# A change to a kernel

A Trainium2 kernel in raw Bass. Each change is traced through the code before it is run; then its result is given, and at the end why.

## The inputs

From the reference program:

~~~python
D_MODEL = 2048
BATCH = 1
SEQ = 256
DEPTH = 1
DEC_BATCH = 8
DEC_SEQ = 4
PAST_LEN = 2048
PAGE_SIZE = 128
N_HEADS = 16
N_KV_HEADS = 4
HEAD_DIM = 64
Q_GROUP = N_HEADS // N_KV_HEADS
ATTN_WIDTH = N_HEADS * HEAD_DIM
KV_WIDTH = N_KV_HEADS * HEAD_DIM
WINDOW = 128
ATTN_BLOCK = 128
ROPE_THETA = 10000.0
POOL_WINDOWS = (2, 4, 8, 16)
N_POOL_GROUPS = 4
POOL_WIDTH = D_MODEL // 2
POOL_GROUP = POOL_WIDTH // N_POOL_GROUPS
POOL_OUT_GROUP = D_MODEL // N_POOL_GROUPS
POOL_HIST = max(POOL_WINDOWS) - 1
IN_WIDTH = ATTN_WIDTH + 2 * KV_WIDTH + POOL_WIDTH + 2 * D_MODEL
PEER_HEADS = 8
N_KEYS = 128
N_EXPERTS = N_KEYS * N_KEYS
D_KEY = 256
HALF_KEY = D_KEY // 2
PEER_TOPK = 16
PEER_CHUNK = 128
ALPHA = (2.0 * DEPTH) ** 0.25
BETA = (8.0 * DEPTH) ** -0.25
LN_EPS = 1e-5
NEG_INF = -1e30
kernel_name = 'hybrid_pool_swa_peer_decode_step'
_drawn_inputs = setup_inputs
def setup_inputs(seed: int = 0) -> dict:
    key = jax.random.key(seed)
    ks = jax.random.split(key, 24)
    f32 = jnp.float32
    buf = min(WINDOW, PAST_LEN)
    nrm = lambda k, shape, scale: jax.random.normal(k, shape, f32) * scale
    return {
        'x_prompt': nrm(ks[0], (BATCH, SEQ, D_MODEL), 1.0),
        'x_sample': nrm(ks[1], (DEC_BATCH, DEC_SEQ, D_MODEL), 1.0),
        'cache_k': nrm(ks[2], (DEC_BATCH, buf, N_KV_HEADS, HEAD_DIM), 1.0),
        'cache_v': nrm(ks[3], (DEC_BATCH, buf, N_KV_HEADS, HEAD_DIM), 1.0),
        'state_pool': nrm(ks[4], (DEC_BATCH, POOL_HIST, POOL_WIDTH), 1.0),
        'w_in': nrm(ks[5], (D_MODEL, IN_WIDTH), D_MODEL ** -0.5),
        'b_in': nrm(ks[6], (IN_WIDTH,), 0.02),
        'attn_sinks': nrm(ks[7], (N_HEADS,), 0.5),
        'w_attn_br': nrm(ks[8], (ATTN_WIDTH, D_MODEL), ATTN_WIDTH ** -0.5),
        'w_pool': nrm(ks[9], (N_POOL_GROUPS, POOL_GROUP, POOL_OUT_GROUP), POOL_GROUP ** -0.5),
        'pool_scale': 1.0 + nrm(ks[10], (N_POOL_GROUPS, POOL_OUT_GROUP), 0.1),
        'w_out': nrm(ks[11], (D_MODEL, D_MODEL), BETA * D_MODEL ** -0.5),
        'ln1_g': 1.0 + nrm(ks[12], (D_MODEL,), 0.02),
        'ln1_b': nrm(ks[13], (D_MODEL,), 0.02),
        'w_query': nrm(ks[14], (D_MODEL, PEER_HEADS * D_KEY), D_MODEL ** -0.5),
        'sub_keys': nrm(ks[15], (PEER_HEADS, 2, N_KEYS, HALF_KEY), HALF_KEY ** -0.5),
        'peer_u': nrm(ks[16], (N_EXPERTS, D_MODEL), D_MODEL ** -0.5),
        'peer_v': nrm(ks[17], (N_EXPERTS, D_MODEL), BETA),
        'ln2_g': 1.0 + nrm(ks[18], (D_MODEL,), 0.02),
        'ln2_b': nrm(ks[19], (D_MODEL,), 0.02),
    }
def setup_inputs(seed=0):
    import zlib
    import numpy as np
    out = dict(_drawn_inputs(seed))
    spreads = {}
    factors = {'b_in': 2.763, 'attn_sinks': 8.0, 'ln2_g': 2.841, 'ln2_b': 2.912}
    for name, (base, spread) in spreads.items():
        noise = np.random.default_rng([zlib.crc32(name.encode()), seed]).standard_normal(out[name].shape)
        drawn = base * np.exp(spread * noise) if base else spread * noise
        out[name] = __import__('jax').numpy.asarray(drawn.astype(out[name].dtype))
    for name, factor in factors.items():
        out[name] = (out[name] * factor).astype(out[name].dtype)
    return out
~~~

## The kernel

This version passes the check below. Parts that the changes do not touch are left out, as marked.

~~~python
from contextlib import ExitStack
import numpy as np
import concourse.bass as bass
from concourse import mybir
F32 = mybir.dt.float32
F32R = mybir.dt.float32r
U32 = mybir.dt.uint32
ALU = mybir.AluOpType
ACT = mybir.ActivationFunctionType
AX_X = mybir.AxisListType.X
P = 128
D = 2048
SEQ = 256
DB, DS = 8, 4
NS = DB * DS
T = SEQ + NS
# ... lines 17 to 24 left out
PH, NK, HK, TOPK = 8, 128, 128, 16
# ... lines 26 to 29 left out
KT = D // P
HU = KT * P // 2
CH = 3
NHALF = 2 * PH
PHASES = {"u": (8, 1), "kv": (4, 1), "q": (8, 1), "gates": (32, 1), "pool": (2, 8), "attn": (8, 2),
          "out": (16, 1), "query": (16, 1), "peer_u": (128, 1), "peer_v": (128, 2)}
UNIT0, OUT0 = {}, {}
_u = _o = 0
for _name, (_n, _k) in PHASES.items():
    UNIT0[_name], OUT0[_name] = _u, _o
    _u += _n
    _o += _n * _k
UNITS = _u
ACT_EV0 = {"u": 0, "kv": 8, "q": 12, "gates": 20, "query": 52, "peer_u": 68}
DVE_EV0 = {"pool": 0, "attn": 16, "out": 32, "peer_v": 48}
SAMPLE_UNITS = 8
HEAD_UNITS = (32 - SAMPLE_UNITS) // QG
POOL_PAIRS = range(1, 8)
AFFINE = 12
BLOCKS = 16
# ... lines 50 to 55 stand in the diff
CONST = {}
_c = 0
for _name, _n in (("ident", 128), ("cos", T), ("sin", T), ("mask", 2 * WIN), ("smask", WIN + NS),
                  ("ratio", PG * 16), ("iota", 128)):
    CONST[_name] = (_c, _c + _n)
    _c += _n
CONSTS = _c
VEC = {}
_c = 0
for _name, _n in (("b_in", 52), ("scale", 16), ("sink", 16), ("ssink", 4), ("g1", 16), ("b1", 16),
                  ("g2", 16), ("b2", 16)):
# ... lines 67 to 69 left out
def const_table():
# ... lines 71 to 76 left out
    pos = np.concatenate([np.arange(SEQ), PAST + np.tile(np.arange(DS), DB)]).astype(np.float32)
# ... lines 78 to 92 left out
class Tally:
    def __init__(self, sem):
        self.sem, self.base, self.k = sem, 0, 0
    def inc(self, instruction):
        instruction.then_inc(self.sem, 1)
# ... lines 98 to 105 left out
def layer(nc, xT, w_in, w_pool, w_attn, w_out, w_query, keysT, peer_u, peer_v, vecs, consts,
# ... lines 107 to 109 left out
    with ctx:
        def sb(name, shape, dt=F32):
            return ctx.enter_context(nc.sbuf_tensor(name, shape, dt))
        def sem(name):
            return ctx.enter_context(nc.semaphore(name))
        a_dram = nc.dram_tensor("gelu_scratch", (2 * BLOCKS, P, 4 * T), F32, kind="Internal").ap()
        g_dram = nc.dram_tensor("gate_scratch", (BLOCKS, P, WITH, 8 * TG), F32, kind="Internal").ap()
        raw = sb("raw", [P, 2, KT * P])
        wh = sb("w_hi", [P, 2, KT * P], F32R)
        wl = sb("w_lo", [P, 2, KT * P], F32R)
        R = sb("R", [P, KT, T])
        ah = sb("a_hi", [P, KT, T], F32R)
        al = sb("a_lo", [P, KT, T], F32R)
        vec = sb("vec", [P, VECS])
        cst = sb("cst", [P, CONSTS])
        ones = sb("ones", [P, P])
# ... lines 126 to 132 left out
        bh = sb("b_hi", [P, KT, TW], F32R)
        bl = sb("b_lo", [P, KT, TW], F32R)
        head = 2 * 4 * T + 2 * 2 * 8 * T
        with (nc.sbuf_tensor("arena_head", [P, head], F32),
              nc.sbuf_tensor("onehots", [P, 2, 3, TOKS, P], F32R) as OH):
            pass
        F = sb("F", [P, (212863 - 4 * (6 * KT * P + 3 * KT * T + 2 * KT * TW + VECS + CONSTS + P)) // 4 - 64])
        def carve(off, *shape):
            n = int(np.prod(shape))
            assert off + n <= F.shape[1], (off, shape, F.shape)
            ap = F[:, off:off + n]
            names = "abcd"[:len(shape)]
            if len(shape) > 1:
                ap = ap.rearrange(f"p ({' '.join(names)}) -> p {' '.join(names)}",
# ... lines 147 to 152 stand in the diff
        for _ in range(2):
            t1, o = carve(o, 2, 16 + SEQ)
            t2, o = carve(o, 2, DB, 20)
            PT.append((t1, t2))
        PD, o = carve(o, 2, T)
        SIN = GG[:, 20:24, :].rearrange("p a t -> p (a t)").rearrange("p (a n) -> p a n", a=8)
        UOUT = GG[:, 30, 0:8 * NS]
        HOUT = GG[:, 31, 0:8 * HIST]
        QK = R[:, 0:8, :]
        K2 = R[:, 8:10, :]
        V2 = R[:, 10:12, :]
        KK = R[:, 10:12, :]
        RT = [R[:, 12:16, :], None]
        QD = R[:, 12:16, :].rearrange("p a t -> p (a t)")[:, 0:2 * DB * 64].rearrange(
            "p (h b n) -> p h b n", h=2, b=DB)
        RT[1], _ = carve(o_front + 8 * (16 + SEQ) + 8 * DB * 20, 4, T)
        KC, o = carve(o_front, 2, DB, P)
        VC, o = carve(o, DB, KW)
        CS, o2 = carve(o_front + 2 * DB * P + DB * KW, 4, P)
# ... lines 172 to 204 left out
        ps = ctx.enter_context(nc.psum_tensor("ps", [P, 8, 512], F32))
        SB4 = ps[:, 2:6, :]
        TB = ps[:, 6, :]
        OB = ps[:, 7, :]
        SUM, SUMSQ = ps[:, 2, 0:T], ps[:, 5, 0:T]
        LNP = (OB[:, 0:T], ps[:, 2, 0:T])
        TMP, RSTD = ps[:, 5, 0:T], TB[:, 0:T]
        HO = (OB[:, 0:256], OB[:, 256:512])
        ident = cst[:, CONST["ident"][0]:CONST["ident"][1]]
        def C(name):
            return cst[:, CONST[name][0]:CONST[name][1]]
        def V(name):
            return vec[:, VEC[name][0]:VEC[name][1]]
        loaded = [sem(f"half_loaded_{n}") for n in range(4)]
# ... lines 219 to 225 stand in the diff
            sem(n) for n in ("consts_in", "caches_in", "state_in", "keys_in", "x_again"))
        d_split, k_rope, q_rope = sem("pooled_split"), sem("k_rotated"), sem("q_rotated")
        q_side = sem("sample_q_side_by_side")
        dve = sem("dve_order")
        v_turned, v_copied = sem("v_turned"), sem("v_copied")
        sc_cache, sc_copied, sc_turned = sem("s_cache_scores"), sem("s_scores_copied"), sem("s_scores_turned")
        s_sm, s_exp, s_prob = sem("s_shifted"), sem("s_exp"), sem("s_probs")
        s_pt, s_ptc, s_pv, s_oh, s_ol = (sem(n) for n in (
            "s_probs_turned", "s_probs_copied", "s_pv", "s_o_hi", "s_o_lo"))
        h_q, h_scores, h_sm, h_exp, h_prob = (sem(n) for n in (
            "h_q_staged", "h_scores", "h_shifted", "h_exp", "h_probs"))
        h_pt, h_ptc, h_pv, h_oh, h_ol = (sem(n) for n in (
            "h_probs_turned", "h_probs_copied", "h_pv", "h_o_hi", "h_o_lo"))
        ln_pe, ln_dve, n_aff, n_hi, n_lo = (sem(n) for n in (
            "ln_pe", "ln_dve", "ln_scaled", "h_hi", "h_lo"))
        n_full, y_affine = sem("h_ready"), sem("y_affine_by_dve")
        ln_mean, ln_pcentred = sem("ln_mean"), sem("ln_centred_by_pool")
        ln_centred, ln_var, ln_sqrt, y_normed = (sem(n) for n in (
            "ln_centred", "ln_variance", "ln_sqrt", "y_normed"))
        shifted, squared, sq_added = sem("r_shifted"), sem("r_squared"), sem("square_added")
        gr_hi, gr_lo, gb_hi, gb_lo = (sem(n) for n in ("gr_hi", "gr_lo", "g_b_hi", "g_b_lo"))
        q_normed = sem("query_normed")
        sc_ev = sem("key_scores_copied")
        r_pe, r_exp_in, r_exp, r_idx = (sem(n) for n in (
            "route_pe", "route_shifted", "route_exp", "route_choices"))
        oh_ready, g_ev, g_stored = sem("onehots_ready"), sem("gates_evicted"), sem("gates_stored")
        a_stored = [sem("gelu_stored_0"), sem("gelu_stored_1")]
        blk_in = [sem("block_in_0"), sem("block_in_1")]
        act_ready, y_init = sem("gated_ready"), sem("y_init")
# ... lines 255 to 260 stand in the diff
            shape = list(a.shape)
            shape[axis] = n
            return a.broadcast_to(shape)
        def block_piece(sp, b, s, n, i=None):
            if n < 2:
                dst, src = AB[:, s, 4 * n:4 * n + 4, :].rearrange("p e t -> p (e t)"), \
                    a_dram[bass.ds(2 * b + n, 1)].rearrange("a p n -> p (a n)")
            else:
                w = slice(0, 5) if n == 2 else slice(5, WITH)
                dst, src = GB[:, s, w, :], g_dram[bass.ds(b, 1), :, w, :].rearrange("a p w n -> p (a w) n")
            if n == 0 and i is not None:
                sp.wait_ge(act_ready, 8 * (2 * i + s + 1))
                for m in range(2):
                    sp.wait_ge(a_stored[m], 16 * (2 * i + s + 3) + 1)
            sp.dma_start(dst, src).then_inc(blk_in[s], 16)
        def gate_bank(j, t):
            return ps[:, 2 + 2 * (j % 2) + t // 2, 256 * (t % 2):256 * (t % 2) + 256].rearrange(
                "p (s e) -> p s e", s=2)
        def own_rows(t, odd):
            return t[64 * odd:64 * odd + 64, 8:16, SEQ:T].rearrange("p (a n) t -> p a n t", a=2)
        def own_cols(odd):
            return OB[64 * odd:64 * odd + 64, :].rearrange("p (a g n t) -> p a g n t", a=2, g=2, n=QG)[:, :, odd]
        def o_tiles(t, m, c):
            return t[:, 8:16, c * P:c * P + P].rearrange("p (a b) t -> p a b t", a=2)[
                :, :, bass.ds(m, 1), :].rearrange("p a b t -> p a (b t)")
        def norm_first(ve, own, link, n, done, take):
            def centre(e):
                ve.wait_ge(ev_dve, done + e + 1)
                ve.scalar_tensor_tensor(out=R[:, e, :], in0=TB[:, 0:T], scalar=-float(KT // 2), in1=R[:, e, :],
                                        op0=ALU.mult, op1=ALU.add).then_inc(shifted, 1)
            def add_sum(e):
                ve.wait_ge(shifted, KT * n + e + 1)
                if e == 0:
                    marks["sum"] = own.inc(ve.tensor_copy(SUM, R[:, e, :]))
                    return
                ve.wait_ge(dve, marks["sum"])
                if e < KT - 1:
                    marks["sum"] = own.inc(ve.tensor_tensor(SUM, SUM, R[:, e, :], ALU.add))
                else:
                    ve.tensor_tensor(SUMF, SUM, R[:, e, :], ALU.add).then_inc(ln_dve, 1)
# ... lines 301 to 313 left out
                    ve.scalar_tensor_tensor(out=bl[:, e, 0:T], in0=R[:, e, :], scalar=V("g1")[:, e:e + 1],
                                            in1=bh[:, e, 0:T].bitcast(F32), op0=ALU.mult, op1=ALU.subtract)\
# ... lines 316 to 323 left out
            ve.tensor_tensor(FIRST, R[:, 0, :], R[:, 1, :], ALU.add).then_inc(ln_dve, 1)
# ... lines 325 to 339 left out
        def norm_tile(act, n, e):
# ... lines 341 to 343 left out
            act.activation(SQ[:, e % 2], R[:, e, :], ACT.Square).then_inc(squared, 1)
            if n == 0:
                act.activation(bh[:, e, 0:T], R[:, e, :], ACT.Copy, scale=V("g1")[:, e:e + 1]).then_inc(gr_hi, 1)
# ... lines 347 to 360 left out
        def norm_last(ve):
            by_pool = [2 * p + j for p in POOL_PAIRS for j in range(2)]
            own_tiles = [e for e in range(KT) if e not in by_pool]
            def affine(e):
                ve.wait_ge(n_aff, KT + e + 1)
                ve.tensor_scalar(R[:, e, :], R[:, e, :], V("g2")[:, e:e + 1], V("b2")[:, e:e + 1],
                                 ALU.mult, ALU.add).then_inc(y_affine, 1)
            for e in own_tiles:
                ve.tensor_tensor(R[:, e, :], R[:, e, :], LNP[0], ALU.subtract).then_inc(ln_centred, 1)
            for e in range(KT):
# ... lines 371 to 374 left out
                ve.tensor_tensor(R[:, e, :], R[:, e, :], RSTD, ALU.mult).then_inc(n_aff, 1)
# ... lines 376 to 379 left out
        def norm_pool(pool):
            pool.wait_ge(ln_mean, 2)
            for p in POOL_PAIRS:
                r = R[:, 2 * p:2 * p + 2, :]
                pool.tensor_tensor(r, r, bc(MEAN, 1, 2), ALU.subtract).then_inc(ln_pcentred, 1)
# ... lines 385 to 387 left out
        def norm_c(pe, n):
            pe.wait_ge(ln_dve, 3 * n + 1)
            pe.matmul(TB[:, 0:T], ones[:, :], FIRST, start=True, stop=True).then_inc(ln_pe, 1)
        def norm_sums(pe, n):
            for k, total in enumerate((SUMF, SQF)):
                pe.wait_ge(ln_dve, 3 * n + 2 + k)
                pe.matmul(LNP[k], ones[:, :], total, start=True, stop=True).then_inc(ln_pe, 1)
        def values(pe, c, probs):
            for g in range(KVH):
                r = slice(64 * (g % 2), 64 * (g % 2) + 64)
                out = HO[c][r, P * (g // 2):P * (g // 2) + P]
                for kb, pr in enumerate(probs):
                    last = pe.matmul(out, VN[:, kb, g * HD:g * HD + HD], pr[:, g, :],
                                     start=(kb == 0), stop=(kb == len(probs) - 1))
            return last
        @block.sync
        def _(sp):
            def load(src, u0, i, j):
                for h in range(2):
                    sp.wait_ge(lo_ready, 2 * (u0 + j) + h - 3 + i * 4)
                    sp.dma_start(raw[:, j % 2, h * HU:h * HU + HU], src[:, h * HU:h * HU + HU])\
                        .then_inc(loaded[2 * (j % 2) + h], 16)
            def stream(src, u0, n, first=0):
# ... lines 411 to 428 stand in the diff
            sp.dma_start(KC, kcT).then_inc(caches_in, 16)
            sp.dma_start(VC, vc).then_inc(caches_in, 16)
            stream(w_in, 24, 28, first=24)
            for n in range(2):
                load(w_pool[n], UNIT0["pool"], 0, n)
            stream(w_attn, UNIT0["attn"], 8)
            sp.wait_ge(h_pv, 2 * QG)
            sp.wait_ge(kv_stored, 32)
            sp.dma_start(R[:, :, :], xT).then_inc(x_again, 16)
            stream(w_out, UNIT0["out"], 8)
            sp.wait_ge(ev_dve, DVE_EV0["attn"] + KT)
            sp.dma_start(SK, keysT).then_inc(keys_in, 16)
            stream(w_out, UNIT0["out"] + 8, 8, first=8)
            stream(w_query, UNIT0["query"], 16)
            stream(peer_u, UNIT0["peer_u"], (BLOCKS - 1) * 8)
            sp.wait_ge(g_stored, 64 * WITH + 65)
            for n in range(2):
                sp.wait_ge(a_stored[n], 33)
            for j in range(8):
                load(peer_u[(BLOCKS - 1) * 8 + j], UNIT0["peer_u"] + (BLOCKS - 1) * 8, 0, j)
                block_piece(sp, j // 4, j // 4, j % 4)
            with sp.Fori(0, BLOCKS // 2 - 1) as i:
                for s in range(2):
                    for j in range(8):
                        load(peer_v[16 * i + 8 * s + j], UNIT0["peer_v"] + 8 * s, 8 * i, j)
                        if j < 4:
                            block_piece(sp, 2 * i + s + 2, s, j, i)
            stream(peer_v, UNIT0["peer_v"] + 112, 16, first=112)
            for e in range(0, KT, 2):
                if e < AFFINE:
                    sp.wait_ge(y_normed, e + 2)
                else:
                    sp.wait_ge(y_affine, e + 2 - AFFINE)
                sp.dma_start(yT[:, e:e + 2, :], R[:, e:e + 2, :]).then_inc(stored, 16)
            sp.wait_ge(stored, 16 * (3 + KT // 2))
        @block.gpsimd
        def _(pool):
            def lower_half(j, h, mark):
                pool.wait_ge(hi_ready, mark)
                s = slice(h * HU, h * HU + HU)
                pool.tensor_tensor(wl[:, j, s], raw[:, j, s], wh[:, j, s].bitcast(F32),
                                   ALU.subtract).then_inc(lo_ready, 1)
# ... lines 471 to 479 stand in the diff
        @block.scalar
        def _(act):
            def hi(phase, i, j):
                units, per = PHASES[phase]
# ... lines 484 to 490 stand in the diff
                act.wait_ge(outs_done, OUT0[phase] + n + 2)
            def units(phase, n, first, body, step=2):
                with act.Fori(0, n // step) as i:
                    for j in range(step):
                        hi(phase, first + step * i, j)
                        body(first + step * i, j)
# ... lines 497 to 530 stand in the diff
                               bias=V("b_in")[:, bass.ds(8 + i + j, 1)]).then_inc(ev_act, 1)
            def ev_q(i, j):
                wait_out("q", i + j)
                act.activation(R[:, bass.ds(i + j, 1), :], ps[:, j:j + 1, 0:T], ACT.Identity,
                               bias=V("b_in")[:, bass.ds(12 + i + j, 1)]).then_inc(ev_act, 1)
            def ev_gate(i, j):
                wait_out("gates", i + j)
                act.activation(GG[:, bass.ds(i + j, 1), :], ps[:, j % 2:j % 2 + 1, 0:T], ACT.Sigmoid,
                               bias=V("b_in")[:, bass.ds(20 + i + j, 1)]).then_inc(ev_act, 1)
            act.wait_ge(u_rows, 2)
            act.dma_start(uT, HOUT.rearrange("p (a s) -> p a s", a=8)).then_inc(u_stored, 16)
            act.dma_start(us, UOUT.rearrange("p (a b s) -> p a b s", a=8, b=DB)).then_inc(u_stored, 16)
            units("kv", 4, 0, ev_kv)
            units("q", 8, 0, ev_q)
# ... lines 545 to 548 left out
            for j in range(SAMPLE_UNITS):
                if j == 0:
                    act.wait_ge(v_turned, 1)
                    act.wait_ge(d_split, PG)
                    act.activation(VN, TB.rearrange("p (a b) -> p a b", a=2), ACT.Copy).then_inc(v_copied, 1)
                    act.activation(VS[0:NS, :], OB[0:NS, 0:KW], ACT.Copy).then_inc(v_copied, 1)
                if j == 3:
                    act.wait_ge(sc_cache, 1)
                    act.activation(CS, ps[:, 2, :].rearrange("p (a b) -> p a b", a=4), ACT.Copy)\
# ... lines 558 to 562 left out
                if j == 6:
                    act.wait_ge(s_pt, 1)
                    act.activation(CS, TB.rearrange("p (a b) -> p a b", a=4), ACT.Copy).then_inc(s_ptc, 1)
                    act.activation(SM[0:NS, 0:2, :].rearrange("p a b -> p (a b)"),
                                   ps[0:NS, 2, :], ACT.Copy).then_inc(s_ptc, 1)
                hi("gates", 0, j)
                if j == 7:
                    act.wait_ge(s_pv, 1)
                    for odd in range(2):
                        act.activation(own_rows(bh, odd), own_cols(odd), ACT.Copy).then_inc(s_oh, 1)
# ... lines 573 to 577 left out
            with act.Fori(0, QG) as m:
                first = SAMPLE_UNITS + HEAD_UNITS * m
                for j in range(HEAD_UNITS):
# ... lines 581 to 587 left out
                    if j in (3, 4, 5):
# ... lines 589 to 591 left out
                        act.activation(dst, TB.rearrange("p (a b) -> p a b", a=4), ACT.Copy).then_inc(h_ptc, 1)
# ... lines 593 to 611 left out
            def ev_query(l):
                act.wait_ge(q_normed, l + 1)
                act.activation(QT[:, l % 2, :], QT[:, l % 2, :], ACT.Identity, scale=-1.0,
                               bias=gb[:, l % 2, 1:2]).then_inc(ev_act, 1)
                g, b = V("g1")[:, l:l + 1], V("b1")[:, l:l + 1]
                act.wait_ge(n_aff, l + 1)
                act.activation(ah[:, l, :], R[:, l, :], ACT.Identity, scale=g, bias=b).then_inc(n_hi, 1)
                act.wait_ge(n_hi, l + 1)
                act.activation(R[:, l, :], R[:, l, :], ACT.Identity, scale=g, bias=b).then_inc(n_full, 1)
# ... lines 621 to 624 left out
            def ev_peer(i, j):
# ... lines 626 to 628 left out
                act.activation(ST[:, j // 4, j % 4, :], ps[:, j % 2, 0:T], ACT.Gelu).then_inc(ev_act, 1)
            def store_half(i, half):
                act.wait_ge(ev_act, ACT_EV0["peer_u"] + 8 * i + 4 * half + 4)
# ... lines 632 to 640 left out
            def peer_block(i, w=None):
                for j in range(8):
                    hi("peer_u", 8 * i, j)
                    if w is not None and j < 4:
# ... lines 645 to 650 left out
            with act.Fori(0, BEFORE - 1) as i:
# ... lines 652 to 654 left out
            with act.Fori(BEFORE - 1, BEFORE + 1) as i:
                peer_block(i)
            with act.Fori(1, WITH) as i:
                peer_block(BEFORE + i, i - 1)
            peer_block(BEFORE + WITH, WITH - 1)
            with act.Fori(BEFORE + WITH + 1, BLOCKS) as i:
                peer_block(i)
            with act.Fori(0, 60) as i:
                for j in range(2):
                    hi("peer_v", 2 * i, j)
            for u in range(8):
                if u < 7:
                    hi("peer_v", 120 + u - u % 2, u % 2)
# ... lines 668 to 672 left out
            for e in range(AFFINE):
                act.wait_ge(n_aff, KT + e + 1)
                act.activation(R[:, e, :], R[:, e, :], ACT.Identity, scale=V("g2")[:, e:e + 1],
                               bias=V("b2")[:, e:e + 1]).then_inc(y_normed, 1)
        @block.vector
        def _(ve):
            own = Tally(dve)
            def link(instruction):
                ve.wait_ge(dve, own.inc(instruction))
            for s in (h_prob, h_ol, g_ev):
                ve.sem_inc(s, 1)
# ... lines 684 to 702 stand in the diff
            for g in range(PG):
                t = slice(2 * g, 2 * g + 2)
                src = (UP[:, t], US[:, t])
                for level in range(g + 1):
                    step = 1 << level
                    lo = 2 * step
                    dst = PT[level % 2]
                    ve.tensor_tensor(dst[0][:, :, lo:], src[0][:, :, lo:], src[0][:, :, lo - step:-step], ALU.add)
                    link(ve.tensor_tensor(dst[1][:, :, :, lo:], src[1][:, :, :, lo:],
                                          src[1][:, :, :, lo - step:-step], ALU.add))
                    src = dst
                link(ve.tensor_tensor(src[0][:, :, 16:32], src[0][:, :, 16:32], bc(ratio[:, g, :], 1, 2), ALU.mult))
                w = 1.0 / (2 << g)
                ve.scalar_tensor_tensor(out=PD[:, :, 0:SEQ], in0=src[0][:, :, 16:], scalar=w,
                                        in1=UP[:, t, 16:], op0=ALU.mult, op1=ALU.subtract)
                for k in range(2):
                    last = ve.scalar_tensor_tensor(
                        out=PD[:, k, SEQ:T].rearrange("p (b s) -> p b s", b=DB), in0=src[1][:, k, :, 16:],
                        scalar=w, in1=US[:, 2 * g + k, :, 16:], op0=ALU.mult, op1=ALU.subtract)
                link(last)
                link(ve.tensor_copy(bh[:, t, 0:T], PD))
                ve.tensor_tensor(bl[:, t, 0:T], PD, bh[:, t, 0:T].bitcast(F32), ALU.subtract).then_inc(d_split, 1)
                ve.wait_ge(d_split, g + 1)
            angles = ps[:, 4, 0:T], ps[:, 5, 0:T]
            for bank, name in zip(angles, ("cos", "sin")):
                link(ve.tensor_copy(bank, C(name)))
            def rope(a, b, t0, t1, n, done):
# ... lines 730 to 734 left out
                ve.tensor_tensor(a, a, t0, ALU.subtract)
                last = ve.tensor_tensor(b, b, t1, ALU.add)
                last.then_inc(done, 1)
            ve.wait_ge(ev_act, 12)
# ... lines 739 to 741 left out
            for n in range(2):
                m = slice(2 * n, 2 * n + 2)
                ve.wait_ge(ev_act, ACT_EV0["q"] + 4 * n + 4)
                rope(qp[:, 0, m], qp[:, 1, m], RT[0][:, m], RT[1][:, m], 2, q_rope)
            def softmax(buf, n, sink, x, shifted):
                link(ve.tensor_reduce(SX[:, 0, x], buf[:, :, 0:n], AX_X, ALU.max))
                link(ve.tensor_tensor(SX[:, 0, x], SX[:, 0, x], sink, ALU.max))
                ve.tensor_tensor(SX[:, 1, x], sink, SX[:, 0, x], ALU.subtract).then_inc(shifted, 1)
# ... lines 750 to 790 left out
            join_halves(QS, lambda r, half: R[r, half:half + 1, :]).then_inc(h_q, 1)
            with ve.Fori(0, QG) as m:
# ... lines 793 to 802 left out
                join_halves(QS, lambda r, half: R[r, bass.ds(2 * m + 2 + half, 1), :]).then_inc(h_q, 1)
                for c, n in ((0, WIN), (1, 2 * WIN)):
                    divide(SM if c == 0 else SP_, n, slice(4 * c, 4 * c + 4), h_exp, 4 * m + 2 * c + 2, h_prob)
                for c in range(2):
                    ve.wait_ge(h_oh, 2 * m + c + 1)
                    ve.tensor_tensor(o_tiles(bl, m, c), HO[c].rearrange("p (a b) -> p a b", a=2),
                                     o_tiles(bh, m, c).bitcast(F32), ALU.subtract).then_inc(h_ol, 1)
                own.stop(QG)
            for o in range(16):
                ve.wait_ge(outs_done, OUT0["pool"] + o + 2)
# ... lines 813 to 815 left out
            with ve.Fori(0, 4) as i:
                own.start(i, 4 * 3)
                for j in range(4):
                    o = 4 * i + j
                    ve.wait_ge(outs_done, OUT0["attn"] + o + 2)
# ... lines 821 to 824 left out
                    ve.tensor_tensor(al[:, bass.ds(o, 1), :], m, ah[:, bass.ds(o, 1), :].bitcast(F32),
                                     ALU.subtract).then_inc(ev_dve, 1)
                own.stop(4)
            ve.wait_ge(x_again, 16)
            def take_out(e):
                ve.wait_ge(outs_done, OUT0["out"] + e + 2)
# ... lines 831 to 835 left out
            ve.sem_inc(sc_ev, 1)
            ve.memset(SC[:, 2], 0.0).then_inc(sc_ev, 1)
            ve.wait_ge(sc_ev, 2)
            def key_scores_copy(l):
                ve.wait_ge(r_pe, l + 1)
                ve.tensor_copy(SC[:, 0:2, l, :], ps[:, KEY_BANK[l % 2], 0:256].rearrange("p (c n) -> p c n", c=2))
                ve.tensor_copy(SC[0:NS, 2, l, :], ps[0:NS, KEY_BANK[l % 2], 256:384]).then_inc(sc_ev, 1)
            def ev_query(l):
                a = ps[:, ROT[l % 4], :]
                ve.wait_ge(outs_done, OUT0["query"] + l + 2)
                if l >= 2:
                    ve.wait_ge(ev_act, ACT_EV0["query"] + l - 1)
# ... lines 848 to 851 left out
            def h_tile(e):
                link(ve.tensor_tensor(R[:, e, :], R[:, e, :], LNP[0], ALU.subtract))
                ve.tensor_tensor(R[:, e, :], R[:, e, :], RSTD, ALU.mult).then_inc(n_aff, 1)
            def h_low(e):
                ve.wait_ge(n_full, e + 2)
                ve.tensor_tensor(al[:, e:e + 2, :], R[:, e:e + 2, :], ah[:, e:e + 2, :].bitcast(F32),
                                 ALU.subtract).then_inc(n_lo, 1)
# ... lines 859 to 869 left out
            ve.tensor_scalar(R[:, :, :], R[:, :, :], ALPHA, None, ALU.mult).then_inc(y_init, 1)
# ... lines 871 to 895 left out
            with ve.Fori(0, PH) as h:
                own.start(h, CH + 15)
                for c in range(CH):
                    a = TV[:, c, bass.ds(2 * h, 1), :].rearrange("p a n -> p (a n)")
                    b = TV[:, c, bass.ds(2 * h + 1, 1), :].rearrange("p a n -> p (a n)")
                    mark = own.inc(ve.tensor_tensor(LS[:, c, :].rearrange("p (a b) -> p a b", a=16),
# ... lines 902 to 922 left out
            for c in range(CH):
                for half, (x, out) in enumerate(((X1, I1), (X2, I2))):
                    e4 = picked.rearrange("p (h k) j -> p h k j", h=PH)
                    ks = bc(bc(iota16, 1, PH), 2, TOPK)
# ... lines 927 to 981 left out
            def gate(s, e):
# ... lines 983 to 986 left out
                ve.tensor_tensor(bl[:, 8 * s + e, 0:T], AB[:, s, e, :], bh[:, 8 * s + e, 0:T].bitcast(F32),
                                 ALU.subtract).then_inc(act_ready, 1)
            def take(o, j, i):
                ve.wait_ge(outs_done, OUT0["peer_v"] + i + o + 2)
                ve.tensor_tensor(R[:, j, :], R[:, j, :], ps[:, ROT[o % 4], 0:T], ALU.add).then_inc(ev_dve, 1)
# ... lines 992 to 996 left out
            def v_block(i, s):
                ve.wait_ge(blk_in[1 - s], 64 * (i + s + 1))
                ve.wait_ge(outs_done, OUT0["peer_v"] + 32 * i + 16 * s + 1)
# ... lines 1000 to 1005 left out
            with ve.Fori(0, BLOCKS // 2 - 1) as i:
# ... lines 1007 to 1011 left out
            def take_last(e):
                ve.wait_ge(outs_done, OUT0["peer_v"] + 16 * (BLOCKS - 1) + e + 2)
                ve.tensor_tensor(R[:, e, :], R[:, e, :], ps[:, ROT[e % 4], 0:T], ALU.add).then_inc(ev_dve, 1)
# ... lines 1015 to 1019 left out
        def _(pe):
            def product(bank, slot, tiles, mh, ml, u, m_wait=None, cols=T):
                out = ps[:, bank, 0:cols]
                for n, (t, k) in enumerate(tiles):
                    w = wh[:, slot, t * P:t * P + P]
                    if t % 8 == 0:
                        pe.wait_ge(hi_ready, 2 * u + t // 8 + 1)
                    if m_wait:
                        pe.wait_ge(m_wait[0], m_wait[1] + n + 1)
                    pe.matmul(out, w, mh(k), start=(n == 0), stop=False)
                    pe.matmul(out, w, ml(k), start=False, stop=False)
                for n, (t, k) in enumerate(tiles):
                    if t % 8 == 0:
                        pe.wait_ge(lo_ready, 2 * u + t // 8 + 1)
                    last = pe.matmul(out, wl[:, slot, t * P:t * P + P], mh(k), start=False,
                                     stop=(n == len(tiles) - 1))
                last.then_inc(outs_done, 1)
            def a_op(t):
                return lambda k: t[:, k, 0:T]
            FULL = [(k, k) for k in range(KT)]
            def unit(phase, evicted, ev0, i, j, mh, ml, m_wait=None):
                pe.wait_ge(evicted, ev0 + i + j - 1)
                product(j % 2, j % 2, FULL, mh, ml, UNIT0[phase] + i + j, m_wait)
            def units(phase, n, first, evicted, ev0, t, step=2):
                with pe.Fori(0, n // step) as i:
                    for j in range(step):
                        unit(phase, evicted, ev0, first + step * i, j, a_op(t[0]), a_op(t[1]))
# ... lines 1047 to 1077 stand in the diff
                unit("gates", ev_act, ACT_EV0["gates"], first, j, a_op(ah), a_op(al))
            pe.wait_ge(ev_act, 12)
            pe.wait_ge(consts_in, 16)
            for c in range(2):
                for v in range(2):
                    pe.transpose(TB[:, (2 * c + v) * P:(2 * c + v + 1) * P], V2[:, v, c * P:c * P + P], ident)
            for v in range(2):
                last = pe.transpose(OB[0:NS, v * P:v * P + P], V2[:, v, SEQ:T], ident)
            last.then_inc(v_turned, 1)
            for j in range(SAMPLE_UNITS):
                if j == 3:
                    pe.wait_ge(q_side, 1)
                    pe.wait_ge(caches_in, 32)
                    for b in range(DB):
                        out = ps[:, 2, :].rearrange("p (n b i) -> p n b i", n=HEADS, b=DB)[:, :, b, :]
# ... lines 1093 to 1096 left out
                if j == 4:
# ... lines 1098 to 1101 left out
                    for half in range(2):
                        for g in range(KVH):
                            r = slice(32 * g, 32 * g + 32)
                            last = pe.matmul(SB4[:, g, 256:256 + NS], QW[r, half].rearrange("p m t -> p (m t)"),
                                             K2[r, half, SEQ:T], start=(half == 0), stop=(half == 1))
                    last.then_inc(sc_turned, 1)
                if j == 6:
# ... lines 1109 to 1111 left out
                    for g in range(KVH):
                        last = pe.transpose(ps[0:NS, 2, g * P:g * P + P], SM[:, g, WIN:WIN + NS], ident)
                    last.then_inc(s_pt, 1)
                if j == 7:
                    pe.wait_ge(s_ptc, 2)
                    pn = SM[0:NS, 0:2, :].rearrange("p a (b c) -> p (a b) c", b=2)
                    for two in range(2):
                        vs = slice(P * two, P * two + P)
                        out = OB[:, 2 * P * two:2 * P * two + 2 * P]
# ... lines 1121 to 1129 left out
            with pe.Fori(0, QG) as m:
                first = SAMPLE_UNITS + HEAD_UNITS * m
# ... lines 1132 to 1162 left out
            pe.wait_ge(ev_act, ACT_EV0["gates"] + 32)
# ... lines 1164 to 1171 left out
            def pairs(phase, i, j, mh, ml):
                for o in range(2):
                    pe.wait_ge(ev_dve, DVE_EV0[phase] + 2 * i + 2 * j + o - 3)
# ... lines 1175 to 1179 left out
            def out_unit(i, j, m_wait=None):
                unit("out", ev_dve, DVE_EV0["out"], i, j, a_op(ah), a_op(al), m_wait=m_wait)
# ... lines 1182 to 1189 left out
            def first_queries(j, ks):
                u = UNIT0["query"] + j
                for n, (w, m) in enumerate(((wh, bh), (wh, bl), (wl, bh))):
                    for k in ks:
                        if j == 0 and n < 2:
                            pe.wait_ge(gr_hi if n == 0 else gr_lo, k + 1)
                        if n != 1 and k % 8 == 0:
                            pe.wait_ge(hi_ready if n == 0 else lo_ready, 2 * u + k // 8 + 1)
# ... lines 1198 to 1200 left out
            def q_unit(i, j):
                l = 4 * i + j
                pe.wait_ge(ev_act, ACT_EV0["query"] + l - 3)
                product(ROT[j], j % 2, FULL, lambda k: bh[:, k, 0:T + 2], lambda k: bl[:, k, 0:T + 2],
                        UNIT0["query"] + l, cols=T + 2)
            def key_scores(l, j):
                pe.wait_ge(ev_act, ACT_EV0["query"] + l + 1)
# ... lines 1208 to 1215 left out
            pe.wait_ge(gb_lo, 2)
# ... lines 1217 to 1221 left out
            for j in range(2):
                first_queries(j, late).then_inc(outs_done, 1)
# ... lines 1224 to 1265 left out
            pe.wait_ge(ev_act, ACT_EV0["peer_u"] + 128)
# ... lines 1267 to 1310 left out
        np.repeat(attn_sinks.reshape(KVH, QG).T, NS, axis=0),
        ln1_g.reshape(KT, P).T, ln1_b.reshape(KT, P).T, ln2_g.reshape(KT, P).T, ln2_b.reshape(KT, P).T], axis=1)
# ... lines 1313 to 1349 left out
~~~

## The check

Each version is built for the chip and then run in the instruction-level simulator with its race detector on. The run must end, and the outputs must be finite and agree with the reference within bounds. A version can fail by a data race, a semaphore race, a deadlock, NaN or inf, wrong values, a read of memory that it has not written, or a refusal by the build. The simulator fills memory that was never written with NaN and refuses most reads of bytes that still belong to an earlier tile.

## Change 1, to the kernel above

~~~diff
--- before.py
+++ after.py
@@ -50,6 +50,8 @@
 BEFORE, WITH = 5, 9
 TOKS = T // (WITH * 8)
 TG = TOKS * 8
+FIRST_UNITS = 4
+QW4 = KT * P // 4
 ROT = (0, 1, 3, 4)
 KEY_BANK = (2, 5)
 TW = T + 8
@@ -147,6 +149,9 @@
                                   **dict(zip(names, shape)))
             return ap, off + n
         GG, o_front = carve(0, 32, T)
+        RAW2, _ = carve(0, 2, KT * P)
+        WH2, WL2 = (t.rearrange("p k t -> p (k t)")[:, 0:2 * KT * P].rearrange("p (u n) -> p u n", u=2)
+                    for t in (bh, bl))
         UP, o = carve(o_front, 8, 16 + SEQ)
         US, o = carve(o, 8, DB, 20)
         PT = []
@@ -219,7 +224,9 @@
         hi_ready, lo_ready = sem("hi_ready"), sem("lo_ready")
         outs_done = sem("outs_done")
         ev_act, ev_dve = sem("evicted_by_act"), sem("evicted_by_dve")
-        x_loaded = [sem(f"x_loaded_{n}") for n in range(4)]
+        x_loaded = [sem(f"x_loaded_{n}") for n in range(8)]
+        w_loaded = [[sem(f"first_w_loaded_{q}_{u}") for u in range(FIRST_UNITS)] for q in range(4)]
+        w0_hi, w0_lo_pool, w0_lo_dve = sem("first_w_hi"), sem("first_w_lo_by_pool"), sem("first_w_lo_by_dve")
         vec_in = sem("vec_in")
         x_hi, x_lo = sem("x_hi_ready"), sem("x_lo_ready")
         consts_in, caches_in, state_in, keys_in, x_again = (
@@ -255,6 +262,8 @@
         stored, u_stored, kv_stored = sem("outputs_stored"), sem("u_stored"), sem("kv_stored")
         ones_set = sem("ones_set")
         u_rows, state_set = sem("u_rows_gathered"), sem("pool_state_set")
+        def first_w(u, slots, more):
+            return slots[:, u, :] if u < 2 else more[:, u - 2, :]
         block = ctx.enter_context(nc.Block())
         def bc(ap, axis, n):
             a = ap.unsqueeze(axis)
@@ -411,18 +420,22 @@
                 with sp.Fori(0, n // 2) as i:
                     for j in range(2):
                         load(src[first + 2 * i + j], u0, i, j)
-            for n in range(4):
-                sp.dma_start(R[:, 4 * n:4 * n + 4, :], xT[:, 4 * n:4 * n + 4, :]).then_inc(x_loaded[n], 16)
-                if n in (0, 1):
-                    for j in range(2):
-                        sp.dma_start(raw[:, j, n * HU:n * HU + HU], w_in[j, :, n * HU:n * HU + HU])\
-                            .then_inc(loaded[2 * j + n], 16)
+            for q in range(4):
+                for h in range(2):
+                    x = slice(4 * q + 2 * h, 4 * q + 2 * h + 2)
+                    sp.dma_start(R[:, x, :], xT[:, x, :]).then_inc(x_loaded[2 * q + h], 16)
+                    for u in (2 * h, 2 * h + 1):
+                        s = slice(QW4 * q, QW4 * q + QW4)
+                        sp.dma_start(first_w(u, raw, RAW2)[:, s], w_in[u, :, s]).then_inc(w_loaded[q][u], 16)
             sp.dma_start(vec[:, :], vecs).then_inc(vec_in, 16)
-            sp.wait_ge(lo_ready, 3)
-            stream(w_in, 2, 2, first=2)
+            for u in (4, 5):
+                for h in range(2):
+                    sp.wait_ge(w0_lo_pool, 4 * h + 2 + u - 3)
+                    sp.dma_start(raw[:, u % 2, h * HU:h * HU + HU], w_in[u, :, h * HU:h * HU + HU])\
+                        .then_inc(loaded[2 * (u % 2) + h], 16)
             sp.dma_start(cst[:, :], consts).then_inc(consts_in, 16)
             sp.dma_start(SIN, stT).then_inc(state_in, 16)
-            stream(w_in, 4, 20, first=4)
+            stream(w_in, 6, 18, first=6)
             sp.wait_ge(d_split, PG)
             sp.wait_ge(u_stored, 32)
             sp.wait_ge(q_rope, 2)
@@ -471,9 +484,15 @@
             def lower(i, j):
                 for h in range(2):
                     lower_half(j, h, 4 * i + 2 * j + h + 1)
-            for n, (h, j) in enumerate(((0, 0), (0, 1), (1, 0), (1, 1))):
-                lower_half(j, h, n + 1)
-            with pool.Fori(1, UNITS // 2) as i:
+            for q in range(4):
+                for u in range(2):
+                    pool.wait_ge(w0_hi, 4 * q + u + 1)
+                    s = slice(QW4 * q, QW4 * q + QW4)
+                    pool.tensor_tensor(wl[:, u, s], raw[:, u, s], wh[:, u, s].bitcast(F32), ALU.subtract)\
+                        .then_inc(w0_lo_pool, 1)
+            pool.wait_ge(w0_lo_pool, 8)
+            pool.sem_inc(lo_ready, 2 * FIRST_UNITS)
+            with pool.Fori(FIRST_UNITS // 2, UNITS // 2) as i:
                 for j in range(2):
                     lower(i, j)
             norm_pool(pool)
@@ -484,7 +503,7 @@
                 act.wait_ge(outs_done, OUT0[phase] + (i + j) * per + 1)
                 k = (j + 1) % 2
                 for h in range(2):
-                    act.wait_ge(loaded[2 * k + h], 16 * (UNIT0[phase] // 2 + (j + 1) // 2 + 1) + i * 8)
+                    act.wait_ge(loaded[2 * k + h], 16 * ((UNIT0[phase] - FIRST_UNITS) // 2 + (j + 1) // 2 + 1) + i * 8)
                     s = slice(h * HU, h * HU + HU)
                     act.activation(wh[:, k, s], raw[:, k, s], ACT.Copy).then_inc(hi_ready, 1)
             def wait_out(phase, n):
@@ -497,34 +516,44 @@
             for s in (h_ptc, *a_stored):
                 act.sem_inc(s, 1)
             act.sem_inc(g_stored, 65)
-            for n in range(4):
-                act.wait_ge(x_loaded[n], 16)
-                act.activation(ah[:, 4 * n:4 * n + 4, :], R[:, 4 * n:4 * n + 4, :], ACT.Copy).then_inc(x_hi, 1)
-                if n in (0, 1):
-                    for j in range(2):
-                        act.wait_ge(loaded[2 * j + n], 16)
-                        s = slice(n * HU, n * HU + HU)
-                        act.activation(wh[:, j, s], raw[:, j, s], ACT.Copy).then_inc(hi_ready, 1)
+            for q in range(4):
+                for h in range(2):
+                    n = 2 * q + h
+                    act.wait_ge(x_loaded[n], 16)
+                    act.activation(ah[:, 2 * n:2 * n + 2, :], R[:, 2 * n:2 * n + 2, :], ACT.Copy).then_inc(x_hi, 1)
+                    for u in (2 * h, 2 * h + 1):
+                        act.wait_ge(w_loaded[q][u], 16)
+                        s = slice(QW4 * q, QW4 * q + QW4)
+                        act.activation(first_w(u, wh, WH2)[:, s], first_w(u, raw, RAW2)[:, s], ACT.Copy)\
+                            .then_inc(w0_hi, 1)
+            act.wait_ge(w0_hi, 16)
+            act.sem_inc(hi_ready, 2 * FIRST_UNITS)
             act.wait_ge(vec_in, 16)
+            def ev_u(i, j, bank=None):
+                bank = j if bank is None else bank
+                wait_out("u", i + j)
+                bias = V("b_in")[:, bass.ds(i + j, 1)]
+                act.activation(UP[:, bass.ds(i + j, 1), 16:16 + SEQ], ps[:, bank:bank + 1, 0:SEQ], ACT.Identity,
+                               bias=bias)
+                act.activation(US[:, bass.ds(i + j, 1), :, 16:20].rearrange("p a b s -> p (a b) s"),
+                               ps[:, bank, SEQ:T].rearrange("p (b s) -> p b s", b=DB),
+                               ACT.Identity, bias=bias).then_inc(ev_act, 1)
+            act.wait_ge(outs_done, 2)
+            for h in range(2):
+                act.wait_ge(loaded[h], 16)
+                s = slice(h * HU, h * HU + HU)
+                act.activation(wh[:, 0, s], raw[:, 0, s], ACT.Copy).then_inc(hi_ready, 1)
+            for u in range(FIRST_UNITS):
+                ev_u(u, 0, bank=u)
+            units("u", 4, 4, ev_u)
             act.activation(bh[:, :, T:T + 1], V("g1").unsqueeze(2), ACT.Copy).then_inc(gb_hi, 1)
             act.activation(bh[:, :, T + 1:T + 2], V("b1").unsqueeze(2), ACT.Copy).then_inc(gb_hi, 1)
-            def ev_u(i, j):
-                wait_out("u", i + j)
-                bias = V("b_in")[:, bass.ds(i + j, 1)]
-                act.activation(UP[:, bass.ds(i + j, 1), 16:16 + SEQ], ps[:, j:j + 1, 0:SEQ], ACT.Identity, bias=bias)
-                act.activation(US[:, bass.ds(i + j, 1), :, 16:20].rearrange("p a b s -> p (a b) s"),
-                               ps[:, j, SEQ:T].rearrange("p (b s) -> p b s", b=DB),
-                               ACT.Identity, bias=bias).then_inc(ev_act, 1)
-            hi("u", 0, 1)
-            for j in range(2):
-                ev_u(0, j)
-            units("u", 6, 2, ev_u)
             act.wait_ge(ev_act, 8)
             act.activation(HOUT.rearrange("p (a s) -> p a s", a=8), UP[:, :, 16 + SEQ - HIST:], ACT.Copy)\
                 .then_inc(u_rows, 1)
             act.activation(UOUT.rearrange("p (a s) -> p a s", a=8 * DB),
                            US[:, :, :, 16:20].rearrange("p a b s -> p (a b) s"), ACT.Copy).then_inc(u_rows, 1)
-            act.wait_ge(x_lo, 4)
+            act.wait_ge(x_lo, 8)
             def ev_kv(i, j):
                 wait_out("kv", i + j)
                 act.activation(R[:, bass.ds(8 + i + j, 1), :], ps[:, j:j + 1, 0:T], ACT.Identity,
@@ -684,19 +713,25 @@
             ve.memset(tiny[:, :], 0.0)
             ve.memset(ones[:, :], 1.0 / D).then_inc(ones_set, 1)
             ve.wait_ge(ones_set, 1)
-            for n in range(4):
-                ve.wait_ge(x_hi, n + 1)
-                s = slice(4 * n, 4 * n + 4)
-                ve.tensor_tensor(al[:, s, :], R[:, s, :], ah[:, s, :].bitcast(F32), ALU.subtract).then_inc(x_lo, 1)
-            for n, name in enumerate(("g1", "b1")):
-                ve.wait_ge(gb_hi, n + 1)
-                ve.tensor_tensor(bl[:, :, T + n:T + n + 1], V(name).unsqueeze(2),
-                                 bh[:, :, T + n:T + n + 1].bitcast(F32), ALU.subtract).then_inc(gb_lo, 1)
+            for q in range(4):
+                for n in (2 * q, 2 * q + 1):
+                    ve.wait_ge(x_hi, n + 1)
+                    x = slice(2 * n, 2 * n + 2)
+                    ve.tensor_tensor(al[:, x, :], R[:, x, :], ah[:, x, :].bitcast(F32), ALU.subtract).then_inc(x_lo, 1)
+                for u in (2, 3):
+                    ve.wait_ge(w0_hi, 4 * q + u + 1)
+                    s = slice(QW4 * q, QW4 * q + QW4)
+                    ve.tensor_tensor(WL2[:, u - 2, s], RAW2[:, u - 2, s], WH2[:, u - 2, s].bitcast(F32),
+                                     ALU.subtract).then_inc(w0_lo_dve, 1)
             ve.memset(UP[:, :, 0:16], 0.0).then_inc(state_set, 1)
             ve.wait_ge(state_in, 16)
             ve.tensor_copy(US[:, :, :, 0:16], SIN[:, :, 16:].rearrange("p a (b s) -> p a b s", b=DB))\
                 .then_inc(state_set, 1)
             ve.wait_ge(ev_act, 8)
+            for n, name in enumerate(("g1", "b1")):
+                ve.wait_ge(gb_hi, n + 1)
+                ve.tensor_tensor(bl[:, :, T + n:T + n + 1], V(name).unsqueeze(2),
+                                 bh[:, :, T + n:T + n + 1].bitcast(F32), ALU.subtract).then_inc(gb_lo, 1)
             ve.wait_ge(consts_in, 16)
             ve.wait_ge(state_set, 2)
             ratio = C("ratio").rearrange("p (g s) -> p g s", g=PG)
@@ -1047,31 +1082,35 @@
             for s in (h_scores, outs_done):
                 pe.sem_inc(s, 1)
             x = (ah, al)
-            def together(mh, ml, come, groups):
-                passes = ((wh, mh), (wh, ml), (wl, mh))
-                def step(j, k, n):
-                    w, m = passes[n]
-                    if n < 2 and k % come[n][1] == 0:
-                        pe.wait_ge(come[n][0], k // come[n][1] + 1)
-                    if n != 1 and k % 8 == 0:
-                        pe.wait_ge(hi_ready if n == 0 else lo_ready, 2 * (k // 8) + j + 1)
-                    last = pe.matmul(ps[:, j, 0:T], w[:, j, k * P:k * P + P], m[:, k, :],
-                                     start=(k == 0 and n == 0), stop=(k == KT - 1 and n == 2))
-                    if k == KT - 1 and n == 2:
-                        last.then_inc(outs_done, 1)
-                k0 = 0
-                for group in groups:
-                    ks = range(k0, k0 + group)
-                    k0 += group
-                    if k0 < KT:
-                        order = [(j, k, n) for n in range(3) for k in ks for j in range(2)]
-                    else:
-                        order = [(j, k, 0) for j in range(2) for k in ks]
-                        order += [(j, k, n) for j in range(2) for n in (1, 2) for k in ks]
-                    for j, k, n in order:
-                        step(j, k, n)
-            together(ah, al, ((x_hi, 4), (x_lo, 4)), (8, 8))
-            units("u", 6, 2, ev_act, 0, x)
+            pe.wait_ge(ones_set, 1)
+            for _ in range(9):
+                pe.matmul(OB[:, 0:P], ones[:, :], ones[:, :], start=True, stop=True)
+            def first_products(q, units, ks):
+                for u in units:
+                    for k in ks:
+                        for m, ready in ((ah, x_hi), (al, x_lo)):
+                            pe.wait_ge(ready, k // 2 + 1)
+                            pe.wait_ge(w0_hi, 4 * q + u + 1)
+                            pe.matmul(ps[:, u, 0:T], first_w(u, wh, WH2)[:, k * P:k * P + P], m[:, k, :],
+                                      start=(k == 0 and m is ah), stop=False)
+            def first_low(q, u):
+                for k in range(4 * q, 4 * q + 4):
+                    ready, n = (w0_lo_pool, 2 * q + u + 1) if u < 2 else (w0_lo_dve, 2 * q + u - 1)
+                    pe.wait_ge(ready, n)
+                    last = pe.matmul(ps[:, u, 0:T], first_w(u, wl, WL2)[:, k * P:k * P + P], ah[:, k, :],
+                                     start=False, stop=(k == KT - 1))
+                return last
+            for q in range(4):
+                for h in range(2):
+                    for ks in (range(4 * q, 4 * q + 2), range(4 * q + 2, 4 * q + 4)):
+                        first_products(q, (2 * h, 2 * h + 1), ks)
+                if q in (1, 2):
+                    for u in range(FIRST_UNITS):
+                        first_low(q - 1, u)
+            for u in range(FIRST_UNITS):
+                first_low(2, u)
+                first_low(3, u).then_inc(outs_done, 1)
+            units("u", 4, 4, ev_act, 0, x)
             units("kv", 4, 0, ev_act, ACT_EV0["kv"], x)
             units("q", 8, 0, ev_act, ACT_EV0["q"], x)
             def gate_unit(first, j):
~~~

### Trace

1. Hunks in order.
 - Constants: `FIRST_UNITS = 4`, `QW4` = 512.
 - Views: `RAW2` at `F` offset 0; `WH2`/`WL2` over `bh`/`bl`.
 - Semaphores: `x_loaded` grows from 4 to 8; 16 `w_loaded`; `w0_hi`, `w0_lo_pool`, `w0_lo_dve`.
 - Helper `first_w`.
 - SP: quarter loads of units 0-3, explicit loads of units 4 and 5, stream from 6.
 - Pool: quarter lows of units 0 and 1, then `sem_inc(lo_ready, 8)`; loop from 2.
 - `hi`: the `loaded` count is rebased by 4 units.
 - ACT: quarter highs, `sem_inc(hi_ready, 8)`, `ev_u` with a bank; g1/b1 high columns moved after the u units; `x_lo` wait 8.
 - DVE: x lows in eighths, `WL2` lows; g1/b1 lows moved after `ev_act` 8.
 - PE: nine warm-up matmuls into `OB`, units 0-3 in banks 0-3, `units("u", 4, 4, ...)`.

2. Does the new storage fit and stay apart? `RAW2` takes 2*2048 = 4096 floats of `F`. T is 288, so `GG` is 9216 floats and `RAW2` ends inside row 14. `SIN` starts at 20*288 = 5760, `HOUT`/`UOUT` use rows 30 and 31, and `UP` starts at 9216. None overlaps. `bh` holds 16*296 = 4736 elements, above the 4096 taken. No SBUF is added. The new semaphores number 4+16+3 = 23; the printed ones come to roughly a hundred, far under the 256 the Trainium skill gives.

3. Do the quarter marks match? ACT runs q, h, then u in (2h, 2h+1), so `w0_hi` after chunk (q,u) is 4q+u+1, the number waited for by Pool, DVE and PE. x piece n=2q+h writes `ah[2n:2n+2]`; PE waits `k // 2 + 1`. At q=3, k=15 that is 8 of 8. Columns 512q..512q+511 are tiles 4q..4q+3, exactly the tiles PE takes. Each first-load DMA has its own semaphore, so no partial count can be filled by another transfer.

4. Low parts: Pool mark for (q,u) is 2q+u+1; PE waits the same for u<2. DVE mark for u=2 is 2q+1 and for u=3 is 2q+2; PE waits `2 * q + u - 1`, the same values. PE calls low for q=0 after products of q=1, for q=1 after q=2, then q=2 and q=3 at the end. Every tile is covered once; `start` falls only on k=0 with `ah`, and `stop` only on k=15. The four open groups are in four different banks, so no `start` clears another group's bits.

5. Could this opening lock up? SP issues all x and first-weight loads with no waits. ACT then needs only those. DVE piece x(2q+1) needs an ACT piece that depends only on loads, and its `WL2` step comes after. Pool follows `w0_hi`. PE follows these and `ones_set`, which DVE raises before its loop. No arrow points back from PE to them.

6. Are unit 4 and 5 loads safe over units 0 and 1? SP waits `4 * h + 2 + u - 3`. For u=4, h=0 that is 3: Pool's (q=1,u=0). For h=1 it is 7: (q=3,u=0). For u=5: 4 and 8. Pool reads after ACT by `w0_hi`, so both readers are done. Unit 6 waits `lo_ready` 2*6-3 = 9, which is Pool's first half of unit 4, after the 8 granted. Since Pool got there through ACT's wait on `loaded[0]` 16, the next increment of `loaded[0]` comes after that wait.

7. Does the rebased `hi` wait for the right load? First use is i=4, j=0, loading unit 5: 16*(-2+0+1)+32 = 16, the first load of slot 1. At i=4, j=1, unit 6: 16*(-2+1+1)+32 = 32, the second of slot 0. At i=6, j=1, unit 8: 48, the third of slot 0 (4, 6, 8). All later `UNIT0` values (8, 12, 20, 52, 54, 62, 78, 94, ...) are even, so the floor division is exact there. Unit 4's own high is done by hand with `loaded[0]` and `loaded[1]` at 16.

8. Are `wh`/`wl` slots free when rewritten? `outs_done` starts at 1, so `act.wait_ge(outs_done, 2)` means unit 0's last matmul finished; it is also the last reader of `wl` slot 0. The Trainium skill says matmuls complete in program order, so earlier reads are over too. Pool's write for unit 4 waits `hi_ready` 9, behind that. For unit 5 `hi("u",4,0)` waits `outs_done` 5, all four first units. `hi_ready` goes 8, 9, 10; PE unit 4 asks 9 and 10, and `lo_ready` likewise.

9. PSUM: `ev_u(u, 0, bank=u)` waits `outs_done` u+2 and reads bank u. PE unit 4 into bank 0 waits `ev_act` 3, unit 5 into bank 1 waits 4; both exceed the eviction they need. Could ACT meet PE in a bank? While ACT reads bank 0, PE is finishing banks 1-3. Banks 2 and 3 are next used for sample scores, long after `ev_act` 12. DVE's `angles` take banks 4 and 5. The warm-up writes `OB`, bank 7, with fp32 `ones` already set; the next printed use is PE's own transpose, which ACT reads only after `v_turned`.

10. Are the borrowed views clobbered too early? Column T of `bh` tile 0 is flat 288, inside `WH2`. ACT writes the g1/b1 columns after `units("u", 4, 4, ev_u)`, which required `outs_done` 9; PE had waited for all `w0_lo_dve`, so DVE's reads are covered as well. DVE writes the `bl` columns after `ev_act` 8 and `gb_hi`. ACT's waits before `gb_hi` reach DVE through PE, but only for work that DVE does before it waits for `ev_act` 8 and `gb_hi`, so nothing circles. Pooling's `bh[:, t, 0:T]` copies come later on DVE, and leave columns T and T+1 intact for `gb_lo` readers.
 `GG` rows over `RAW2` are first written by `ev_gate`, behind gates `outs_done`, hence behind the same chain.

11. Other moved reads: `vec` is read by ACT after `vec_in`; DVE's g1 read follows `gb_hi`. `R` rows 8+ are overwritten by kv only after `x_lo` 8, all eight pieces. `UP` columns 0:16 (DVE) and 16+ (ACT) are disjoint, as are the matching `US` columns. Pooling still waits `state_set` 2 and `ev_act` 8.

12. Operand legality: `WH2`/`WL2` are F32R like `wh`, matmul pairs stay F32R with F32R, and DVE reads `WH2` through `bitcast(F32)`. Pool touches SBUF only, and all start at partition 0. The parameter `units` in `first_products` shadows the helper only inside that function. The `tiny` location is left out; whether it is kept beside `GG`, whose rows contain `RAW2`, is not shown.

13. No fault was found. The riskiest access is the loan of `bh`/`bl` to units 2 and 3, with constants later landing in the same bytes; the waits in `ev_u` on `outs_done`, up to 9 for unit 7, close it for ACT, and `ve.wait_ge(ev_act, 8)` for DVE. The forecast is a pass, with residual doubt in the left-out lines.

Verdict before the run: it passes the check (chance of passing: 88 in 100).

### Result

The version passed the check. It also gave the right result on a Trainium2 chip.

## Why change 1 passed

A near version failed with a data race:

~~~text
RaceCondition: Single-core race (core 0)
READ(w_hi) without proper synchronization with prior op WRITE(w_hi) which is Activation instruction #47, but this READ is only synchronized with Activation instructions through #44.
Prior Instruction I-1082 : ACT Activation wait:S[half_loaded_0]>=R[Activation_tmp_1047] out=[dt.float32r@w_hi_set:[[4096, 128], [1, 1024]]] in=[dt.float32@raw_set:[[4096, 128], [1, 1024]], 0, 1, 0] func=ActivationFunctionType.Copy  update:S[hi_ready]++1
[cut]
~~~

From that version to this one:

~~~diff
--- before.py
+++ after.py
@@ -1112,5 +1112,4 @@
                 first_low(3, u).then_inc(outs_done, 1)
             units("u", 4, 4, ev_act, 0, x)
-            units("u", 6, 2, ev_act, 0, x)
             units("kv", 4, 0, ev_act, ACT_EV0["kv"], x)
             units("q", 8, 0, ev_act, ACT_EV0["q"], x)
~~~

The easiest place to break is PE's march through the `wh` slots: each wait on `hi_ready` asks only for a least count, so units must run once each, in order. `units("u", 4, 4, ev_act, 0, x)` runs units 4 to 7 after the hand-written units 0 to 3. Unit 4 asks `hi_ready` 9 and 10, unit 7 asks 15 and 16. In `hi`, ACT rewrites a slot only after `act.wait_ge(outs_done, OUT0[phase] + (i + j) * per + 1)`; `outs_done` starts at 1 and rises once per u unit, so that count means the slot's previous unit is finished.

The near version kept `units("u", 6, 2, ev_act, 0, x)` after it, repeating units 2 to 7. Repeated unit 2 asks `hi_ready` only 5 and 6, long met, while ACT may refill slot 0 for unit 8 once `outs_done` is 8. The read is then ordered with an older copy and not the newer one. The message says this: a read of `w_hi` synchronised through Activation #44, against the write #47, a 1024-column Copy that waits on `half_loaded_0`. That #47 is a slot 0 refill by `hi` is likely; its unit is not named. The repeats would also add six to `outs_done`. The ordering rule comes from the code's counts and the message.

The trace in hindsight. The forecast was right. Step 8 decided it: `outs_done` 2 and 5 before slots 0 and 1 are rewritten, `hi_ready` 9 and 10 for unit 4; step 10 adds `outs_done` 9 after unit 7. The trace did not ask whether any u unit runs twice, the fault of the near version, though its counts hold only if none does. Step 12 left open whether `tiny` lies "beside `GG`", on left-out lines. The pass settles for the simulator that doubt and the loan of `bh` and `bl`; the chip's right result is separate evidence.

To carry over. When units of a counted stream are moved out of a loop into hand-written code, check that the loops left behind cover each remaining unit exactly once, since a repeated unit finds its at-least waits already met and reads slots being refilled.
